# A change to a kernel

A Trainium2 kernel in raw Bass. Each change is traced through the code before it is run; then its result is given, and at the end why.

## The inputs

From the reference program:

~~~python
D_MODEL = 1024
BATCH = 1
SEQ = 1024
DEPTH = 1
DEC_BATCH = 8
DEC_SEQ = 4
PAST_LEN = 2048
PAGE_SIZE = 128
ATT_WIDTH = D_MODEL // 2
CONV_WIDTH = D_MODEL - ATT_WIDTH
DIFF_HEAD_DIM = 64
ATT_V_DIM = 2 * DIFF_HEAD_DIM
N_ATT_HEADS = ATT_WIDTH // ATT_V_DIM
IN_COLS = 3 * ATT_WIDTH + 2 * CONV_WIDTH
CONV_K = 31
N_BUCKETS = 32
MAX_DISTANCE = 128
N_MEM = 256
N_X_HEADS = 4
X_HEAD_DIM = D_MODEL // N_X_HEADS
D_FF = ((8 * D_MODEL + 3 * 256 - 1) // (3 * 256)) * 256
Q_BLOCK = 128
RMS_EPS = 1e-6
LN_EPS = 1e-5
ATT_SCALE = DIFF_HEAD_DIM ** -0.5
X_SCALE = X_HEAD_DIM ** -0.5
kernel_name = "hymba_diffattn_conformer_step"
~~~

The reference program's inputs, by name, type and shape:

~~~text
x_prompt: float32 [1, 1024, 1024]
x_sample: float32 [8, 4, 1024]
mem_prompt: float32 [1, 256, 1024]
cache_k: float32 [1, 160, 128, 4, 128]
cache_v: float32 [1, 160, 128, 4, 128]
state_conv: float32 [1, 8, 30, 512]
cache_mem_k: float32 [1, 8, 256, 4, 256]
cache_mem_v: float32 [1, 8, 256, 4, 256]
page_table: int32 [8, 16]
rel_bias_table: float32 [32, 4]
norm_mix_pre: float32 [1, 1024]
norm_mix_post: float32 [1, 1024]
w_in: float32 [1, 1024, 2560]
lambda_q1: float32 [1, 64]
lambda_k1: float32 [1, 64]
lambda_q2: float32 [1, 64]
lambda_k2: float32 [1, 64]
subln_g: float32 [1, 128]
dw_w: float32 [1, 31, 512]
dw_b: float32 [1, 512]
conv_ln_g: float32 [1, 512]
conv_ln_b: float32 [1, 512]
beta_att: float32 [1, 512]
beta_conv: float32 [1, 512]
w_out: float32 [1, 1024, 1024]
norm_x_pre: float32 [1, 1024]
norm_x_post: float32 [1, 1024]
w_xq: float32 [1, 1024, 1024]
w_xk: float32 [1, 1024, 1024]
w_xv: float32 [1, 1024, 1024]
w_xo: float32 [1, 1024, 1024]
norm_ffn_pre: float32 [1, 1024]
norm_ffn_post: float32 [1, 1024]
w_gate: float32 [1, 1024, 2816]
w_up: float32 [1, 1024, 2816]
w_down: float32 [1, 2816, 1024]
~~~

## The kernel

This version passes the check below. Parts that the changes do not touch are left out, as marked.

~~~python
import math
from contextlib import ExitStack
import numpy as np
import concourse.bass as bass
from concourse import mybir
F32 = mybir.dt.float32
F32R = mybir.dt.float32r
I32 = mybir.dt.int32
ALU = mybir.AluOpType
ACT = mybir.ActivationFunctionType
AX = mybir.AxisListType
ds = bass.ds
P = 128
D = 1024
# ... lines 15 to 17 left out
T = TP + TS
KT = D // P
CHUNK = T // 3
NH = 4
CT = 4
CK = 31
# ... lines 24 to 27 left out
QT = TP // P
ROWS = 8
SC = DB * NH * ROWS
SCALE = 64 ** -0.5
XSCALE = 256 ** -0.5
# ... lines 33 to 43 left out
TILE0 = {k: 2 * v for k, v in PAIR0.items()}
# ... lines 45 to 67 left out
def hymba_step(nc, io):
    ctx = ExitStack()
    with ctx:
        def sem(name):
            return ctx.enter_context(nc.semaphore(name))
        base = (nc.sbuf_base + 31) // 32 * 32
        XB = KT * T * 4
        R1, R2A, R2B, R3 = base, base + 2 * XB, base + 3 * XB, base + 4 * XB
        RW = R3 + XB
        RC = RW + 32768
        TB4 = T * 4
        def at(name, shape, dt, off):
            return nc.alloc_sbuf_tensor_at(name, shape, dt, offset=off)
        XH = at("XH", [P, KT, T], F32R, R1)
        XL = at("XL", [P, KT, T], F32R, R1 + XB)
        H = at("H", [P, KT, T], F32, R2A)
        QK = at("QK", [P, KT, T], F32, R2A)
# ... lines 85 to 88 left out
        WH = [at(f"WH{i}", [P, 8, P], F32R, RW + 16384 + 4096 * i) for i in range(2)]
        WL = [at(f"WL{i}", [P, 8, P], F32R, RW + 24576 + 4096 * i) for i in range(2)]
        IDENT = at("IDENT", [P, P], F32, RC)
        ONES = at("ONES", [P, P], F32, RC + 512)
        VECS = at("VECS", [P, 72], F32, RC + 1024)
        DW = at("DW", [P, 128], F32, RC + 1312)
        SMALL = at("SMALL", [P, 128], F32, RC + 1824)
        BIAST = at("BIAST", [P, NH, 256], F32, RC + 2336)
# ... lines 97 to 107 left out
        DWROWS = at("DWROWS", [CK * CT, P], F32, R1 + 512)
# ... lines 109 to 113 left out
        XIN = [at(f"XIN{i}", [P, D], F32, R3 + 4096 * i) for i in range(4)]
        XSIN = at("XSIN", [TS, D], F32, R3 + 16384)
        GP = at("GP", [P, CT, CK - 1 + TP], F32, R2B)
        GS = at("GS", [P, CT, DB, CK - 1 + DS], F32, R2B + 16864)
# ... lines 118 to 120 left out
        VTOK = at("VTOK", [P, QT, 512], F32, R3)
        CY = at("CY", [P, CT, T], F32, R3 + 16384)
        PT = at("PT", [P, P], I32, R2B + 21216 + 2 * TB4)[64:65, :]
        OTHER = at("OTHER", [TS, DB], F32, RC + 1824 + 352)
        VS = at("VS", [P, NH, TS], F32, R3 + 33280)
        OSB = at("OSB", [P, P], F32, R3 + 33280)
        PG = at("PG", [P, PAGES, 512], F32, R1)
        SD = at("SD", [P, 2, PAGES * P], F32, R1 + 32768)
        CNEW = at("CNEW", [P, CT, TS], F32, R1 + 36864)
# ... lines 130 to 139 left out
            u = [at(f"{tag}t{i}", [P, T], F32, off2 + TB4 * i) for i in range(2)]
            return t + u
        N0 = [None] + [at(f"N0{i}", [P, T], F32, R3 + 20480 + TB4 * i) for i in range(3)] \
            + [at(f"N0t{i}", [P, T], F32, R2B + 21216 + TB4 * i) for i in range(2)]
# ... lines 144 to 149 stand in the diff
        MH = at("MH", [P, KT, NMEM], F32R, R1)
        ML = at("ML", [P, KT, NMEM], F32R, R1 + 8192)
        VMT = at("VMT", [P, KT, NMEM], F32, R1 + 16384)
        KMTOK = at("KMTOK", [P, 2, D], F32, R1 + 24576)
# ... lines 154 to 164 left out
        PS = ctx.enter_context(nc.psum_tensor("PS", [P, 8, 512], F32))
# ... lines 166 to 168 left out
        EPS, LEPS = SMALL[:, 0:1], SMALL[:, 1:2]
        NLAM = SMALL[:, 2:3]
        LAMW = SMALL[0:1, 4:12]
        GATT = SMALL[:, 12:16]
# ... lines 173 to 180 left out
        XNM = [SMALL[:, 52 + 4 * i:56 + 4 * i] for i in range(2)]
        XSUM = [SMALL[:, 60 + 4 * i:64 + 4 * i] for i in range(2)]
        XRS = [SMALL[:, 68 + 4 * i:72 + 4 * i] for i in range(2)]
        XMXS, XNMS, XSUMS, XRSS = (SMALL[:, 76 + i:77 + i] for i in range(4))
        def vec(name, i=0):
            c = VROW[name] + i
            return VECS[:, c:c + 1]
        def bc3(ps_first):
            return PS[:, ps_first:ps_first + 3, 0:CHUNK]
# ... lines 190 to 198 left out
        def tok3(ap):
            return ap.rearrange("p (c n) -> p c n", c=3)
# ... lines 201 to 208 left out
        ones_ok = sem("ones_ok")
# ... lines 210 to 229 left out
        in_hi = sem("in_hi")
        in_lo = sem("in_lo")
        IN = {"mix": 0, "out": KT, "x": 2 * KT, "xo": 3 * KT, "ffn": 4 * KT}
        OF = {"mix": n_mix, "x": n_x, "ffn": n_ffn}
        glu_done = sem("glu_done")
        conv_step = sem("conv_step")
# ... lines 236 to 254 left out
        p_done = sem("p_done")
        rsum = sem("rsum")
        w_ok = sem("w_ok")
        w_turned = sem("w_turned")
        wt_ok = sem("wt_ok")
        pv_done = sem("pv_done")
# ... lines 261 to 274 left out
        sm_a = sem("sm_a")
        sm_p = sem("sm_p")
        v_used = sem("v_used")
        dec_v = sem("dec_v")
# ... lines 279 to 284 stand in the diff
        YN = {"out": 0, "xo": KT, "d2": 2 * KT}
        mem_in = sem("mem_in")
        mem_turned = sem("mem_turned")
        mem_hi = sem("mem_hi")
# ... lines 289 to 314 left out
        e_taken = sem("e_taken")
        e_out = [sem(f"e_out{i}") for i in range(2)]
        block = ctx.enter_context(nc.Block())
        SET_BVEC, SET_ALL = 7, 12
# ... lines 319 to 326 stand in the diff
        def _(sp):
            def pair_in(p, slot, halves, first=False):
                if not first:
                    sp.wait_ge(split_done, 2 * p - 2 + AHEAD_RAW)
                for dst, src in halves:
                    sp.dma_start(dst, src).then_inc(raw_landed[slot], 16)
            def columns(w, slot, col):
                rows = w.rearrange("(k p) n -> p k n", p=P)
                kt = w.shape[0] // P
                return [(RAW[slot][:, a:b, :], rows[:, a:b, ds(col, 256)])
                        for a, b in ((0, kt // 2), (kt // 2, kt))]
# ... lines 338 to 363 left out
            sp.wait_ge(tile_done, TILE0["out"] + AHEAD)
            sp.wait_ge(pt_in, 16)
            n_pages = io["cache_k"].shape[1]
            def page_in(cache, b, j):
                page = sp.value_load(PT[:, ds(PAGES * b + j, 1)], min_val=0, max_val=n_pages - 1)
                src = cache[0].rearrange("n s h d -> n s (h d)")[ds(page, 1), :, :].rearrange("n s d -> (n s) d")
                sp.dma_start(PG[:, j, :], src).then_inc(pg_in[j], 16)
# ... lines 371 to 406 left out
        def _(pool):
            def store(dst, src, s=outs):
                pool.dma_start(dst, src).then_inc(s, 16)
            pool.memset(IDENT[:, :], 0.0).then_inc(ident_ok, 1)
            pool.memset(ONES[:, :], 1.0).then_inc(ones_ok, 1)
# ... lines 412 to 414 left out
            pool.memset(GP[:, :, 0:CK - 1], 0.0).then_inc(ones_ok, 1)
            pool.memset(EPS, RMS_EPS).then_inc(ones_ok, 1)
            pool.memset(LEPS, LN_EPS).then_inc(ones_ok, 1)
            pool.wait_ge(set_v, SET_BVEC)
            pool.dma_start(bD, BVEC[:, :].unsqueeze(1).to_broadcast([NH, P, 384])).then_inc(bvec_out, 16)
# ... lines 420 to 480 left out
            pool.wait_ge(tile_done, TILE0["xo"] + AHEAD)
# ... lines 482 to 487 left out
            pool.wait_ge(psum_free, TILE0["xo"] + AHEAD)
# ... lines 489 to 518 left out
        def _(act):
            def copy(dst, src, **kw):
                return act.activation(dst, src, ACT.Copy, **kw)
            def load(dst, src, s=rows_in):
                act.dma_start(dst, src).then_inc(s, 16)
            act.sem_inc(psum_free, AHEAD)
            for name, key in (("norm_mix_pre", "mix_pre"), ("norm_mix_post", "mix_post"),
                              ("norm_x_pre", "x_pre"), ("norm_x_post", "x_post"),
                              ("norm_ffn_pre", "ffn_pre"), ("norm_ffn_post", "ffn_post"),
                              ("subln_g", "subln"), ("dw_b", "dw_b"), ("conv_ln_g", "ln_g"),
                              ("conv_ln_b", "ln_b"), ("beta_att", "b_att"), ("beta_conv", "b_conv")):
# ... lines 530 to 542 left out
            with act.Fori(0, 2) as i:
                for j in range(4):
                    act.wait_ge(x_turned, 4 * i + j + 1)
                    copy(H[:, 0:4, ds(512 * i + P * j, P)], PS[:, 2 * j, :].rearrange("p (k t) -> p k t", t=P))\
                        .then_inc(x_taken_a, 1)
            act.wait_ge(x_turned, QT + 1)
            copy(H[:, :, TP:T], PS[:, 0, 0:KT * TS].rearrange("p (k t) -> p k t", t=TS)).then_inc(x_taken_a, 1)
            def root(dst, src, s, width=D, eps=EPS):
                act.activation(dst, src, ACT.Sqrt, scale=1.0 / width, bias=eps).then_inc(s, 1)
            def pre_norm(norm, scratch, joined=True):
# ... lines 553 to 560 left out
                root(tok3(r[:, :]), bc3(3), norm["root"])
                for k in range(KT):
                    act.wait_ge(norm["scaled"], k + 1)
                    copy(XH[:, k, :], pr[k % 2][:, :]).then_inc(in_hi, 1)
            def post_norm(norm, scratch):
                act.wait_ge(norm["y_summed"], 1)
                root(tok3(scratch[0][:, :]), bc3(0), norm["y_root"])
            act.wait_ge(x_taken_v, QT)
            act.wait_ge(x_taken_a, QT + 1)
            act.wait_ge(ones_ok, 4)
# ... lines 571 to 576 stand in the diff
                act.wait_ge(glu_done, 2 * i)
                copy(tok3(ST[0][:, :]), bc3(0)).then_inc(psum_free, 1)
                act.wait_ge(tile_done, t0 + 2 * i + 2 + AHEAD)
                act.activation(tok3(ST[1][:, :]), bc3(3), ACT.Sigmoid).then_inc(psum_free, 1)
            act.wait_ge(glu_done, 2 * CT)
            act.wait_ge(h_spilled, 16)
            with act.Fori(0, NH // 2) as i:
                for s in range(2):
                    t = 8 + 2 * i + s
                    act.wait_ge(tile_done, t0 + t + 1 + AHEAD)
                    copy(tok3(ST[s][:, :]), bc3(3 * s)).then_inc(kv_staged, 1)
                    copy(tok3(QK[:, ds(2 * i + s, 1), :].rearrange("p a t -> p (a t)")), bc3(3 * s))\
# ... lines 589 to 591 left out
                    copy(KTOK[:, :, :].rearrange("p (a i) d -> p a (i d)", a=2), PS[:, 6:8, :]).then_inc(kv_taken, 1)
            with act.Fori(0, NH // 2) as i:
                for s in range(2):
                    t = 12 + 2 * i + s
                    act.wait_ge(tile_done, t0 + t + 1 + AHEAD)
                    copy(tok3(ST[s][:, :]), bc3(3 * s)).then_inc(kv_staged, 1)
                    copy(VS[:, ds(2 * i + s, 1), :].rearrange("p a t -> p (a t)"),
                         PS[:, 3 * s + 2, CHUNK - TS:CHUNK]).then_inc(psum_free, 1)
                    act.wait_ge(kv_turned, NH + 2 * i + s + 1)
                    copy(VTOK[:, :, ds(256 * i + P * s, P)],
                         PS[:, 6:8, :].rearrange("p a (i d) -> p (a i) d", d=P)).then_inc(kv_taken, 1)
            with act.Fori(0, NH // 2) as i:
                for s in range(2):
                    act.wait_ge(tile_done, t0 + 16 + 2 * i + s + 1 + AHEAD)
                    copy(tok3(QK[:, ds(NH + 2 * i + s, 1), :].rearrange("p a t -> p (a t)")), bc3(3 * s))\
                        .then_inc(psum_free, 1)
            act.wait_ge(new_turned, 1)
            copy(KNEW[:, :], PS[0:TS, 6, :]).then_inc(new_taken, 1)
            copy(VNEW[:, :], PS[0:TS, 7, :]).then_inc(new_taken, 1)
            act.wait_ge(conv_turned, 1)
            copy(CTOK[0:CK - 1, 0, :], PS[0:CK - 1, 6, :]).then_inc(conv_taken, 1)
            copy(CTOK[:, 1, :], PS[0:TS, 7, :]).then_inc(conv_taken, 1)
            def att_exp(h, qb, m):
# ... lines 615 to 617 left out
                act.activation(PB[r][:, m, 0:n], PSF[:, TP * m:TP * m + n], ACT.Exp, bias=NMX2[r][:, m:m + 1],
                               scale=SCALE, accum_out=SUM2[r][:, m:m + 1]).then_inc(p_done, 1)
            def att_take(h, qb):
                s = slot(h, qb)
                for g, (a, b) in enumerate(groups(qb)):
                    act.wait_ge(w_turned, group0(h, qb) + g + 1)
                    if g == 0:
                        act.wait_ge(pv_done, s)
                    copy(WT[:, a:b, :].rearrange("p a t -> p (a t)"), PS[:, 4, 0:P * (b - a)]).then_inc(wt_ok, 1)
                act.wait_ge(pv_done, s + 1)
                act.wait_ge(rsum, s + 1)
                act.wait_ge(o_turned, s)
                copy(OSB[:, :], PS[:, 5, 0:P], scale=RS2[qb % 2][:, 0:1]).then_inc(o_ok, 1)
            def half_pages(batch, half, a, b):
                for j in range(a, b):
                    act.wait_ge(k_turned, PAGES * batch + 8 * half + j + 1)
                    copy(KTS[j % 2][:, :], PS[:, 6 + j % 2, :]).then_inc(k_taken, 1)
# ... lines 635 to 646 left out
            for src, sums in ((SD, DSUM), (SNR, DSUMN)):
                for g in range(2):
                    act.activation(src[:, g, :], src[:, g, :], ACT.Exp, bias=DNM[:, g:g + 1], scale=SCALE,
                                   accum_out=sums[:, g:g + 1]).then_inc(sm_a, 1)
            for c in range(8):
                act.wait_ge(sm_p, 2 + c)
                copy(SD[:, c // 4, 512 * (c % 4):512 * (c % 4) + 512], PS[:, 6 + c % 2, :]).then_inc(sm_a, 1)
            with act.Fori(2, NH) as h:
                for qb in reversed(range(QT)):
                    if qb < QT - 1:
                        att_take(h, qb + 1)
                    for m in range(2):
                        att_exp(h, qb, m)
# ... lines 660 to 688 stand in the diff
                    for s in range(2):
                        n = 2 * i + s
                        act.wait_ge(y_added, YN[name] + n)
                        act.wait_ge(tile_done, t1 + n + 1 + AHEAD)
                        act.activation(tok3(TA[:, :]), bc3(3 * s), ACT.Square).then_inc(y_squared, 1)
                        copy(tok3(Y[:, ds(n, 1), :].rearrange("p a t -> p (a t)")), bc3(3 * s)).then_inc(psum_free, 1)
            act.wait_ge(outs, 16 * STORED_MIXER)
            take_y("out")
            for k in range(KT):
                act.wait_ge(mem_turned, k + 1)
                copy(MH[:, k, :], PS[:, 6 + k % 2, 0:NMEM]).then_inc(mem_hi, 1)
            post_norm(n_x, NM)
            t1 = TILE0["mem"]
            def mem_tile(i, s, dst):
                act.wait_ge(tile_done, t1 + i + s + 1 + AHEAD)
                copy(dst, PS[:, 3 * s, 0:NMEM]).then_inc(psum_free, 1)
# ... lines 705 to 708 left out
            for n in range(4):
                act.wait_ge(memkv_turned, n + 1)
                dst = KMTOK if n < 2 else VM
                copy(dst[:, n % 2, :].rearrange("p (a d) -> p a d", a=2), PS[:, 6:8, :]).then_inc(memkv_taken, 1)
# ... lines 713 to 715 left out
            t1 = TILE0["xq"]
            with act.Fori(0, KT // 2) as i:
                for s in range(2):
                    act.wait_ge(tile_done, t1 + 2 * i + s + 1 + AHEAD)
                    copy(tok3(Y[:, ds(2 * i + s, 1), :].rearrange("p a t -> p (a t)")), bc3(3 * s)).then_inc(psum_free, 1)
            act.wait_ge(psum_free, TILE0["xo"] + AHEAD)
            act.wait_ge(tile_done, TILE0["xo"] + AHEAD)
            act.wait_ge(mem_v_out, 16)
            def stage_query(q):
                copy(Q2S[q % 2][:, :, :], Y[:, :, P * q:P * q + P]).then_inc(q2_ok, 1)
            def cross_pair(i, last):
                for s in range(2):
                    q = 2 * i + s
                    act.wait_ge(x_negmax, q + 1)
                    for h in range(NH):
                        act.activation(XP[s][:, h, :], PSF[:, 1024 * s + NMEM * h:1024 * s + NMEM * (h + 1)], ACT.Exp,
                                       bias=XNM[s][:, h:h + 1], scale=XSCALE, accum_out=XSUM[s][:, h:h + 1])\
                            .then_inc(x_p, 1)
                    if not last:
                        act.wait_ge(xs_done, q + 1)
                        copy(Q2S[s][:, :, :], Y[:, :, ds(256 * i + 256 + P * s, P)]).then_inc(q2_ok, 1)
                    act.wait_ge(x_pt, q + 1)
                    copy(XPT[s][:, :, :].rearrange("p (a k) t -> p a (k t)", a=2), PS[:, 4:6, :]).then_inc(x_ptok, 1)
# ... lines 739 to 743 left out
            with act.Fori(0, DB) as b:
                for n in range(4):
                    act.wait_ge(ck_turned, 4 * b + n + 1)
                    copy(CKT[n % 2][:, :, :].rearrange("p a t -> p (a t)"), PS[:, 4 + n % 2, :]).then_inc(ck_taken, 1)
# ... lines 748 to 750 left out
            for k in range(KT):
                act.wait_ge(xsm_v, XSM_ALL)
                act.wait_ge(x_out, QT)
                copy(XH[:, k, :], Y[:, k, :]).then_inc(in_hi, 1)
# ... lines 755 to 758 left out
            for g, n in enumerate(GROUPS):
                t1 = TILE0[f"g{g}"]
                with act.Fori(0, n) as i:
                    act.wait_ge(tile_done, t1 + 2 * i + 1 + AHEAD)
                    act.wait_ge(psum_free, t1 + 2 * i + AHEAD)
                    act.activation(tok3(TA[:, :]), bc3(0), ACT.Silu).then_inc(psum_free, 1)
# ... lines 765 to 767 left out
                    copy(HH[:, ds(i, 1), :].rearrange("p a t -> p (a t)"), TB[:, :]).then_inc(hid_hi, 1)
# ... lines 769 to 775 left out
                if g == 2:
                    for n in range(KT):
                        act.wait_ge(psum_free, TILE0["d2"] + n + 1 + AHEAD)
# ... lines 779 to 789 left out
        def _(dve):
            def split_at(t_base, i4, v):
# ... lines 792 to 796 left out
                dve.tensor_copy(WH[v % 2][:, :, :], raw).then_inc(hi_done, 1)
# ... lines 798 to 802 left out
            for n in range(2):
                dve.tensor_tensor_reduce(LROWS[:, 2 * n, :], LROWS[:, 2 * n, :], LROWS[:, 2 * n + 1, :], 1.0, 0.0,
                                         ALU.mult, ALU.add, LAMW[:, n:n + 1]).then_inc(set_v, 1)
            dve.memset(TAB[NBUCKET:NBUCKET + 1, :], 1.0).then_inc(set_v, 1)
            dve.wait_ge(set_a, 1)
            dve.tensor_tensor(LAMW[:, 4:5], LAMW[:, 3:4], LAMW[:, 2:3], ALU.subtract).then_inc(set_v, 1)
            dve.wait_ge(set_v, 4)
            dve.tensor_scalar(LAMW[:, 5:6], LAMW[:, 4:5], -LAM_INIT, None, ALU.add).then_inc(set_v, 1)
# ... lines 811 to 815 left out
            dve.tensor_copy(DW[:, 0:CK * CT], PS[:, 6, P:P + CK * CT]).then_inc(set_v, 1)
# ... lines 817 to 822 left out
            dve.tensor_scalar(GATT, VECS[:, VROW["b_att"]:VROW["b_att"] + NH], vec("subln"), 1.0 - LAM_INIT,
                              ALU.mult, ALU.mult).then_inc(set_v, 1)
            for a in range(2):
                dve.wait_ge(set_pe, 5 + a)
                dve.tensor_copy(GS[:, :, 4 * a:4 * a + 4, 0:CK - 1],
                                PS[:, 4 - a, 0:480].rearrange("p (c b t) -> p c b t", c=CT, b=4)).then_inc(set_v, 1)
# ... lines 829 to 833 left out
            def pre_norm(name, scratch, gain):
                norm, first = OF[name], IN[name]
                r, pr = scratch[1], scratch[4:6]
                dve.wait_ge(norm["root"], 1)
                dve.reciprocal(r[:, :], r[:, :]).then_inc(inverse, 1)
                dve.wait_ge(inverse, {"mix": 1, "x": 3, "ffn": 5}[name])
                def low(k):
                    dve.wait_ge(in_hi, first + k + 1)
                    dve.tensor_tensor(XL[:, k, :], pr[k % 2][:, :], XH[:, k, :].bitcast(F32), ALU.subtract)\
                        .then_inc(in_lo, 1)
                for k in range(KT):
                    if k >= 2:
                        dve.wait_ge(in_lo, first + k - 1)
                    dve.scalar_tensor_tensor(out=pr[k % 2][:, :], in0=H[:, k, :], scalar=vec(gain, k), in1=r[:, :],
                                             op0=ALU.mult, op1=ALU.mult).then_inc(norm["scaled"], 1)
# ... lines 849 to 851 left out
            def post_norm(norm, scratch, gain, spills=16):
                r = scratch[0]
                dve.wait_ge(norm["y_root"], 1)
                dve.reciprocal(r[:, :], r[:, :]).then_inc(inverse, 1)
                dve.wait_ge(inverse, {"mix_post": 2, "x_post": 4, "ffn_post": 6}[gain])
                for k in range(KT):
                    dve.scalar_tensor_tensor(out=Y[:, k, :], in0=Y[:, k, :], scalar=vec(gain, k), in1=r[:, :],
                                             op0=ALU.mult, op1=ALU.mult).then_inc(norm["y_scaled"], 1)
                    for n in ([k - 1] if k % 2 == 0 and k else [k] if k == KT - 1 else []):
                        dve.wait_ge(norm["y_scaled"], n + 1)
                        dve.wait_ge(h_back, spills)
                        dve.tensor_tensor(H[:, n, :], H[:, n, :], Y[:, n, :], ALU.add).then_inc(norm["h_new_v"], 1)
# ... lines 864 to 866 left out
            with dve.Fori(0, CT // 2) as i:
                for s in range(2):
# ... lines 869 to 873 left out
                    dve.tensor_tensor(GP[:, ds(pair, 1), CK - 1:CK - 1 + TP].rearrange("p a t -> p (a t)"),
                                      a[:, 0:TP], b[:, 0:TP], ALU.mult).then_inc(glu_done, 1)
                    dve.tensor_tensor(GS[:, ds(pair, 1), :, CK - 1:CK - 1 + DS].rearrange("p a b t -> p (a b) t"),
                                      a[:, TP:T].rearrange("p (b t) -> p b t", t=DS),
                                      b[:, TP:T].rearrange("p (b t) -> p b t", t=DS), ALU.mult).then_inc(glu_done, 1)
            def conv(j):
                dve.wait_ge(conv_step, 8 * j)
                for c in range(CT):
                    w = DW[:, ds(CT * j + c, 1)]
                    dve.scalar_tensor_tensor(out=CY[:, c, 0:TP], in0=GP[:, c, ds(j, TP)], scalar=w,
                                             in1=CY[:, c, 0:TP], op0=ALU.mult, op1=ALU.add).then_inc(conv_step, 1)
# ... lines 885 to 891 stand in the diff
                    split_at(8, i, v + 2)
                    if v == 0:
                        conv(5 * i)
                    conv(5 * i + v + 1)
            def att_out(h, qb):
                s = slot(h, qb)
                dve.wait_ge(o_turned, s + 1)
                dve.tensor_copy(QK[:, ds(NH + h, 1), P * qb:P * qb + P].rearrange("p a t -> p (a t)"),
                                PS[:, 4, 0:P]).then_inc(att_ok, 1)
            def att_slot(h, qb, tap=None):
# ... lines 902 to 907 left out
                bias = BIAST[:, ds(h, 1), 256 - near:256].to_broadcast([P, 2, near])
                dve.tensor_tensor(sc[:, :, n - near:n], sc[:, :, n - near:n], bias, ALU.add).then_inc(slot_v, 1)
# ... lines 910 to 912 left out
                dve.tensor_scalar(NMX2[r], MX2[r], -SCALE, None, ALU.mult).then_inc(negmax, 1)
# ... lines 914 to 917 left out
                dve.wait_ge(p_done, 2 * s + 2)
                dve.reciprocal(RS2[r], SUM2[r]).then_inc(rsum, 1)
                dve.wait_ge(rsum, s + 1)
                dve.scalar_tensor_tensor(out=RAT[r], in0=SUM2[r][:, 0:1], scalar=NLAM, in1=RS2[r][:, 1:2],
                                         op0=ALU.mult, op1=ALU.mult).then_inc(slot_v, 1)
                dve.wait_ge(slot_v, 3 * s + 3)
                dve.scalar_tensor_tensor(out=PB[r][:, 0, 0:n], in0=PB[r][:, 1, 0:n], scalar=RAT[r],
                                         in1=PB[r][:, 0, 0:n], op0=ALU.mult, op1=ALU.add).then_inc(w_ok, 1)
# ... lines 926 to 951 left out
            dve.tensor_copy(B4[:, :, :], SB15[:, :, :, :].rearrange("p h j q -> p (h j q)").unsqueeze(1)
                            .to_broadcast([P, 4, NH * ROWS])).then_inc(sm_v, 1)
            for b in range(DB):
                for j in range(2):
                    v = SNEW[:, 32 * b:32 * b + 32].rearrange("p (h j q) -> p j h q", h=NH, j=2)[:, j, :, :]
                    x = dve.scalar_tensor_tensor(out=v, in0=v, scalar=OTHER[:, b:b + 1],
                                                 in1=NB[:, :, :].rearrange("p q h -> p h q"),
                                                 op0=ALU.add, op1=ALU.add)
# ... lines 960 to 963 left out
            dve.tensor_tensor(last, last, PS[:, 6, 0:P].unsqueeze(1).to_broadcast([P, 2, P]), ALU.add)\
# ... lines 965 to 967 left out
            dve.tensor_reduce(DMX, SD[:, :, :], AX.X, ALU.max).then_inc(sm_v, 1)
            dve.tensor_reduce(DMXN, SNR[:, :, :], AX.X, ALU.max).then_inc(sm_v, 1)
            dve.wait_ge(sm_v, 7)
# ... lines 971 to 976 stand in the diff
            dve.reciprocal(DRS, DSUM).then_inc(sm_v, 1)
            dve.wait_ge(sm_v, 11)
            dve.tensor_tensor(SNR[:, :, :], SNR[:, :, :], DRS.unsqueeze(2).to_broadcast([P, 2, TS]), ALU.mult)\
# ... lines 980 to 983 left out
            with dve.Fori(2, NH) as h:
# ... lines 985 to 992 left out
                dve.tensor_scalar(OB[:, :], PS[:, 7, :], DRS[:, ds(h - 2, 1)], None, ALU.mult).then_inc(ob_ok, 1)
# ... lines 994 to 1001 left out
            dve.tensor_tensor(PM[:, :], PM[:, :], PS[:, 6, 0:SC], ALU.add).then_inc(dec_v, 1)
            dve.wait_ge(dec_v, 1)
            o = PM[:, :].rearrange("p (b h j q) -> p h j b q", b=DB, h=NH, j=2)
            for h in range(NH):
# ... lines 1006 to 1036 stand in the diff
                dve.wait_ge(squares_zero, YN[name] // KT + 1)
                def tile(i, v, ahead):
                    if ahead:
                        split_at(t1, i, v + 2)
                    n = 4 * i + v
                    if accumulate:
                        dst = Y[:, ds(n, 1), :].rearrange("p a t -> p (a t)") if not isinstance(n, int) else Y[:, n, :]
                        dve.wait_ge(tile_done, t1 + n + 1 + AHEAD)
                        dve.tensor_tensor(tok3(dst), bc3(3 * (v % 2)), tok3(dst), ALU.add).then_inc(psum_free, 1)
                    dve.wait_ge(y_squared, YN[name] + n + 1)
                    dve.wait_ge(y_added, YN[name] + n)
                    dve.tensor_tensor(TB[:, :], TB[:, :], TA[:, :], ALU.add).then_inc(y_added, 1)
# ... lines 1049 to 1058 left out
            for k in range(KT):
                dve.wait_ge(mem_hi, k + 1)
                dve.tensor_tensor(ML[:, k, :], PS[:, 6 + k % 2, 0:NMEM], MH[:, k, :].bitcast(F32), ALU.subtract)\
                    .then_inc(mem_lo, 1)
            post_norm(n_x, NM, "mix_post")
            with dve.Fori(0, PAIRS["mem"] // 2) as i:
                for v in range(4):
                    split_at(TILE0["mem"], i, v + 2)
            dve.wait_ge(memkv_turned, 4)
            pre_norm("x", NM, "x_pre")
            with dve.Fori(0, PAIRS["xq"] // 2) as i:
                for v in range(4):
                    split_at(TILE0["xq"], i, v + 2)
            def cross_weights(q, s):
# ... lines 1073 to 1076 left out
                dve.tensor_scalar(XNM[s], XMX[s], -XSCALE, None, ALU.mult).then_inc(x_negmax, 1)
                dve.wait_ge(x_p, NH * q + NH)
                dve.reciprocal(XRS[s], XSUM[s]).then_inc(xq_v, 1)
                dve.wait_ge(xq_v, 2 * q + 2)
                dve.tensor_tensor(XP[s][:, :, :], XP[s][:, :, :], XRS[s].unsqueeze(2).to_broadcast([P, NH, NMEM]),
                                  ALU.mult).then_inc(x_pn, 1)
# ... lines 1083 to 1098 left out
            dve.tensor_scalar(XNMS, XMXS, -XSCALE, None, ALU.mult).then_inc(xsm_v, 1)
            dve.wait_ge(xsm_a, 1)
            dve.reciprocal(XRSS, XSUMS).then_inc(xsm_v, 1)
            dve.wait_ge(xsm_v, 3)
            dve.tensor_scalar(XS[:, :], XS[:, :], XRSS, None, ALU.mult).then_inc(xsm_v, 1)
# ... lines 1104 to 1114 left out
            for k in range(KT):
                dve.wait_ge(in_hi, IN["xo"] + k + 1)
                dve.tensor_tensor(XL[:, k, :], Y[:, k, :], XH[:, k, :].bitcast(F32), ALU.subtract).then_inc(in_lo, 1)
# ... lines 1118 to 1121 left out
            for g, n in enumerate(GROUPS):
                t1 = TILE0[f"g{g}"]
                assert t1 % 4 == 0
                def hidden(i, s, n0):
# ... lines 1126 to 1131 left out
                    dve.tensor_tensor(tok3(TB[:, :]), bc3(3), tok3(TA[:, :]), ALU.mult).then_inc(psum_free, 1)
                    dve.wait_ge(hid_hi, n0 + f + 1)
                    dve.tensor_tensor(HL[:, ds(f, 1), :].rearrange("p a t -> p (a t)"), TB[:, :],
                                      HH[:, ds(f, 1), :].rearrange("p a t -> p (a t)").bitcast(F32),
                                      ALU.subtract).then_inc(hid_lo, 1)
# ... lines 1137 to 1140 left out
                t1 = TILE0[f"d{g}"]
# ... lines 1142 to 1145 left out
                elif g == 1:
                    with dve.Fori(0, KT // 4) as i:
                        for v in range(4):
                            split_at(t1, i, v + 2)
                            dst = tok3(Y[:, ds(4 * i + v, 1), :].rearrange("p a t -> p (a t)"))
                            dve.wait_ge(tile_done, t1 + 4 * i + v + 1 + AHEAD)
                            dve.tensor_tensor(dst, bc3(3 * (v % 2)), dst, ALU.add).then_inc(psum_free, 1)
# ... lines 1153 to 1166 left out
        def _(pe):
            pe.sem_inc(tile_done, AHEAD)
            def turn(dst, src):
                k = src.shape[0]
                return pe.transpose(dst, src, IDENT[0:k, 0:k])
            def tile(t, u, xh, xl, kt=KT, chunks=3, width=CHUNK):
                pe.wait_ge(split_done, t + 1 + AHEAD_RAW)
                pe.wait_ge(psum_free, t + 1)
                for c in range(chunks):
                    cols = slice(width * c, width * c + width)
                    out = PS[:, 3 * u + c, 0:width]
                    for k in range(kt):
                        pe.matmul(out, WH[u][:, k, :], xh[:, k, cols], start=(k == 0), stop=False)
# ... lines 1180 to 1206 stand in the diff
                    for u in range(2):
                        tile(TILE0[name] + 2 * i + u, u, xh, xl, **kw)
            pe.wait_ge(ident_ok, 2)
            pe.wait_ge(ones_ok, 1)
            pe.wait_ge(rows_in, 16 * 20)
            turn(PS[:, 6, 0:NVEC], VROWS[:, :]).then_inc(set_pe, 1)
            turn(PS[:, 6, P:P + CK * CT], DWROWS[:, :]).then_inc(set_pe, 1)
# ... lines 1214 to 1220 left out
            pe.matmul(PS[:, 5, 32:33], ONES[0:1, :], LAMW[:, 5:6], start=True, stop=True).then_inc(set_pe, 1)
            pe.wait_ge(state_in, 32)
            for a in range(2):
                for c in range(CT):
# ... lines 1225 to 1240 left out
            def sum_over_channels(first, src, start, stop):
                for c in range(3):
                    mm = pe.matmul(PS[:, first + c, 0:CHUNK], ONES[:, :], src[:, CHUNK * c:CHUNK * c + CHUNK],
                                   start=start, stop=stop)
                return mm
            def pre_norm(norm, scratch):
                pe.wait_ge(x_taken_v, QT)
                for k in range(KT):
                    pe.wait_ge(norm["squared"], k + 1)
                    sum_over_channels(3, scratch[2 + k % 2], k == 0, k == KT - 1).then_inc(norm["summed"], 1)
            pre_norm(n_mix, N0)
            t0 = TILE0["in"]
            first_tile(t0, XH, XL, input_of("mix"))
# ... lines 1254 to 1285 left out
            def scores(h, qb):
# ... lines 1287 to 1289 left out
                pe.wait_ge(p_done, 2 * s)
# ... lines 1291 to 1296 left out
            def weigh(h, qb, pages_read=None):
# ... lines 1298 to 1301 left out
                def turn_group(g, a, b):
# ... lines 1303 to 1305 left out
                    x.then_inc(w_turned, 1)
# ... lines 1307 to 1320 left out
                x.then_inc(pv_done, 1)
# ... lines 1322 to 1366 left out
            pe.wait_ge(sm_v, 3)
            pe.wait_ge(k_taken, DB * PAGES)
            turn(PS[:, 6, 0:P], B4[:, :, :].rearrange("p b c -> p (b c)"))
# ... lines 1370 to 1375 stand in the diff
                    a = 512 * (c % 4) + P * k
                    x = turn(PS[:, 6 + c % 2, P * k:P * k + P], SD[:, c // 4, a:a + P])
                x.then_inc(sm_p, 1)
# ... lines 1379 to 1410 left out
                              SNEW[:, :].rearrange("p (b h r) -> p b h r", b=DB, h=NH)[:, :, h, :],
                              start=True, stop=True)
            x.then_inc(sm_p, 1)
# ... lines 1414 to 1429 stand in the diff
            pe.wait_ge(mem_in, 16)
            for k in range(KT):
                if k >= 2:
# ... lines 1433 to 1439 left out
            project("mem", MH, ML, chunks=1, width=NMEM)
            for n in range(4):
                src = KMT if n < 2 else VMT
                pe.wait_ge(psum_free, TILE0["xq"] + AHEAD)
                pe.wait_ge(memkv_taken, n)
                for k in range(KT):
                    x = turn(PS[:, 6 + k // 4, P * (k % 4):P * (k % 4) + P], src[:, k, P * (n % 2):P * (n % 2) + P])
                x.then_inc(memkv_turned, 1)
            pre_norm(n_x, NM)
            project("xq", XH, XL, input_of("x"))
            pe.wait_ge(memkv_taken, 4)
            pe.wait_ge(psum_free, TILE0["xo"] + AHEAD)
# ... lines 1452 to 1575 left out
~~~

## The check

Each version is built for the chip and then run in the instruction-level simulator with its race detector on. The run must end, and the outputs must be finite and agree with the reference within bounds. A version can fail by a data race, a semaphore race, a deadlock, NaN or inf, wrong values, a read of memory that it has not written, or a refusal by the build. The simulator fills memory that was never written with NaN and refuses most reads of bytes that still belong to an earlier tile. The race detector takes semaphore waits and drains, with what follows from them, as order. Queue order serves between TensorE's matmuls and transposes, except in the row-tile case below; on another engine it does not order a compute instruction's write after an earlier compute instruction's read, whatever the distance. It also counts as data races, when nothing orders them, two engines on one PSUM bank and 32-partition quadrant, reads included; two matmuls from different row tiles of one tiling mode into one bank and quadrant; and two Pool instructions in which different Q7 cores both read or both write the same 16 partitions, the cores being counted from each operand's start partition. A wait on an engine's compute instruction covers its earlier compute instructions. Most reads of SBUF or PSUM bytes last written under another tensor's name are refused, padding included.

## Change 1, to the kernel above

~~~diff
--- before.py
+++ after.py
@@ -144,6 +144,7 @@
         NM = norm_scratch("NM", R2B + 16384, RC + 2336)
         MG = [at(f"MG{i}", [P, T], F32, R2B + 21216 + TB4 * i) for i in range(2)] \
             + [at(f"MGt{i}", [P, T], F32, RC + 2336 + TB4 * i) for i in range(2)]
+        SEL = at("SEL", [P, NH, P], F32, R3)
         MRAW = at("MRAW", [P, 2, D], F32, R2B + 8192)
         KMT = at("KMT", [P, KT, NMEM], F32, R2B)
         VM = at("VM", [P, 2, D], F32, R2B + 8192)
@@ -279,6 +280,7 @@
         mg_a = sem("mg_a")
         mg_p = sem("mg_p")
         mg_v = sem("mg_v")
+        cy_ok = sem("cy_ok")
         squares_zero = sem("squares_zero")
         y_squared = sem("y_squared")
         y_added = sem("y_added")
@@ -319,8 +321,9 @@
         SM_NEG, SM_ALL = 9, 13
         SM_EXP, SM_TURNED = 4, 12
         DEC_ALL = 5
-        MG_H = 9
-        MG_DONE = MG_H + 3 * NH
+        MGP_VAR, MGP_HEAD, MGP_WIDE = 1, 1 + CT, 1 + CT + NH
+        MGA_ROOT, MGA_HEAD, MGA_ROOTH = CT + 1, CT + 1, CT + NH + 2
+        MGV_INV, MGV_INVH = CT + 1, 2 * CT + 2
         XSM_ALL = 9
         STORED_MIXER, OUT_STORES = 6, 7
         @block.sync
@@ -571,6 +574,9 @@
             act.wait_ge(set_v, SET_ALL)
             act.wait_ge(bvec_out, 16)
             pre_norm(n_mix, N0, joined=False)
+            act.wait_ge(ones_ok, 5)
+            for c in range(CT):
+                act.activation(CY[:, c, :], CY[:, c, :], ACT.Identity, bias=vec("dw_b", c)).then_inc(cy_ok, 1)
             t0 = TILE0["in"]
             with act.Fori(0, CT) as i:
                 act.wait_ge(tile_done, t0 + 2 * i + 1 + AHEAD)
@@ -660,29 +666,30 @@
                 att_take(h, 0)
             for c in range(CT):
                 act.wait_ge(mg_v, c + 1)
+                act.wait_ge(w_turned, 12 * NH)
                 if c >= 2:
-                    act.wait_ge(mg_p, 1 + c - 1)
+                    act.wait_ge(mg_p, MGP_VAR + c - 1)
                 act.activation(MG[c % 2][:, :], CY[:, c, :], ACT.Square).then_inc(mg_a, 1)
-            act.wait_ge(mg_p, 1 + CT)
+            act.wait_ge(mg_p, MGP_VAR + CT)
             root(tok3(MG[2][:, :]), bc3(3), mg_a, 512, LEPS)
-            for c in range(CT):
-                act.wait_ge(mg_v, CT + 1 + c + 1)
-                act.activation(CY[:, c, :], CY[:, c, :], ACT.Silu, scale=vec("ln_g", c), bias=vec("ln_b", c))\
-                    .then_inc(mg_a, 1)
             for h in range(NH):
                 act.wait_ge(dec_v, DEC_ALL)
                 act.wait_ge(att_ok, NH * QT)
                 if h >= 2:
-                    act.wait_ge(mg_p, 1 + CT + h - 1)
+                    act.wait_ge(mg_p, MGP_HEAD + h - 1)
                 act.activation(MG[h % 2][:, :], QK[:, NH + h, :], ACT.Square).then_inc(mg_a, 1)
-                act.wait_ge(mg_p, 1 + CT + h + 1)
-                if h >= 2:
-                    act.wait_ge(mg_v, MG_H + 3 * (h - 1))
-                root(tok3(MG[2 + h % 2][:, :]), bc3(3 * (h % 2)), mg_a, P)
-            for k in range(KT):
-                act.wait_ge(mg_v, MG_DONE)
-                src = QK[:, NH + k, :] if k < NH else CY[:, k - NH, :]
-                copy(XH[:, k, :], src).then_inc(in_hi, 1)
+            act.wait_ge(mg_p, MGP_HEAD + NH)
+            root(tok3(MG[3][:, :]), bc3(0), mg_a, P)
+            for c in range(CT):
+                act.wait_ge(mg_v, MGV_INV + c + 1)
+                act.activation(CY[:, c, :], CY[:, c, :], ACT.Silu, scale=vec("ln_g", c), bias=vec("ln_b", c))\
+                    .then_inc(mg_a, 1)
+            for c in range(CT):
+                act.wait_ge(mg_a, MGA_ROOTH + c + 1)
+                act.activation(XH[:, NH + c, :], CY[:, c, :], ACT.Identity, scale=vec("b_conv", c)).then_inc(in_hi, 1)
+            for h in range(NH):
+                act.wait_ge(mg_v, MGV_INVH + h + 1)
+                copy(XH[:, h, :], QK[:, NH + h, :]).then_inc(in_hi, 1)
             def take_y(name):
                 t1 = TILE0[name]
                 with act.Fori(0, KT // 2) as i:
@@ -885,7 +892,7 @@
                     y = CY[:, c, TP:T].rearrange("p (b t) -> p b t", t=DS)
                     dve.scalar_tensor_tensor(out=y, in0=GS[:, c, :, ds(j, DS)], scalar=w, in1=y,
                                              op0=ALU.mult, op1=ALU.add).then_inc(conv_step, 1)
-            dve.wait_ge(ones_ok, 5)
+            dve.wait_ge(cy_ok, CT)
             dve.wait_ge(glu_done, 2 * CT)
             with dve.Fori(0, 3) as i:
                 for v in range(4):
@@ -971,6 +978,11 @@
             dve.tensor_tensor(DMX, DMX, DMXN, ALU.max).then_inc(sm_v, 1)
             dve.wait_ge(sm_v, 8)
             dve.tensor_scalar(DNM, DMX, -SCALE, None, ALU.mult).then_inc(sm_v, 1)
+            dve.wait_ge(mg_p, 1)
+            dve.wait_ge(conv_step, 8 * CK)
+            for c in range(CT):
+                dve.scalar_tensor_tensor(out=tok3(CY[:, c, :]), in0=bc3(0), scalar=-1.0 / 512,
+                                         in1=tok3(CY[:, c, :]), op0=ALU.mult, op1=ALU.add).then_inc(mg_v, 1)
             dve.wait_ge(sm_a, SM_EXP)
             dve.tensor_tensor(DSUM, DSUM, DSUMN, ALU.add).then_inc(sm_v, 1)
             dve.wait_ge(sm_v, 10)
@@ -1006,31 +1018,31 @@
                 dve.scalar_tensor_tensor(out=QK[:, NH + h, TP:T].rearrange("p (b q) -> p b q", q=DS),
                                          in0=o[:, h, 1, :, :], scalar=NLAM, in1=o[:, h, 0, :, :],
                                          op0=ALU.mult, op1=ALU.add).then_inc(dec_v, 1)
-            dve.wait_ge(conv_step, 8 * CK)
-            for c in range(CT):
-                dve.tensor_scalar(CY[:, c, :], CY[:, c, :], vec("dw_b", c), None, ALU.add).then_inc(conv_step, 1)
-            dve.wait_ge(mg_p, 1)
-            for c in range(CT):
-                dve.wait_ge(conv_step, 8 * CK + c + 1)
-                x = dve.scalar_tensor_tensor(out=tok3(CY[:, c, :]), in0=bc3(0), scalar=-1.0 / 512,
-                                             in1=tok3(CY[:, c, :]), op0=ALU.mult, op1=ALU.add)
-                x.then_inc(mg_v, 1)
-            dve.wait_ge(mg_a, CT + 1)
+            dve.wait_ge(pv_done, NH * QT)
+            for h in range(NH):
+                dve.tensor_copy(SEL[:, h, :], IDENT[:, 32 * h:32 * h + 1].to_broadcast([P, P]))
+            dve.wait_ge(mg_a, MGA_ROOT)
             dve.reciprocal(MG[2][:, :], MG[2][:, :]).then_inc(mg_v, 1)
-            dve.wait_ge(mg_v, CT + 1)
+            dve.wait_ge(mg_v, MGV_INV)
             for c in range(CT):
                 dve.tensor_tensor(CY[:, c, :], CY[:, c, :], MG[2][:, :], ALU.mult).then_inc(mg_v, 1)
+            dve.wait_ge(mg_a, MGA_ROOTH)
+            dve.reciprocal(MG[3][:, :], MG[3][:, :]).then_inc(mg_v, 1)
+            def low_conv(c):
+                dve.wait_ge(in_hi, IN["out"] + c + 1)
+                dve.scalar_tensor_tensor(out=XL[:, NH + c, :], in0=CY[:, c, :], scalar=vec("b_conv", c),
+                                         in1=XH[:, NH + c, :].bitcast(F32), op0=ALU.mult, op1=ALU.subtract)\
+                    .then_inc(in_lo, 1)
+            for c in range(CT):
+                low_conv(c)
             for h in range(NH):
-                dve.wait_ge(mg_a, 2 * CT + 1 + 2 * (h + 1))
-                dve.reciprocal(MG[2 + h % 2][:, :], MG[2 + h % 2][:, :]).then_inc(mg_v, 1)
-                dve.wait_ge(mg_v, MG_H + 3 * h + 1)
-                dve.scalar_tensor_tensor(out=QK[:, NH + h, :], in0=QK[:, NH + h, :], scalar=GATT[:, h:h + 1],
-                                         in1=MG[2 + h % 2][:, :], op0=ALU.mult, op1=ALU.mult).then_inc(mg_v, 1)
-                dve.tensor_scalar(CY[:, h, :], CY[:, h, :], vec("b_conv", h), None, ALU.mult).then_inc(mg_v, 1)
-            for k in range(KT):
-                src = QK[:, NH + k, :] if k < NH else CY[:, k - NH, :]
-                dve.wait_ge(in_hi, IN["out"] + k + 1)
-                dve.tensor_tensor(XL[:, k, :], src, XH[:, k, :].bitcast(F32), ALU.subtract).then_inc(in_lo, 1)
+                dve.wait_ge(mg_p, MGP_WIDE + h + 1)
+                dve.scalar_tensor_tensor(out=tok3(QK[:, NH + h, :]), in0=bc3(3 * (h % 2)), scalar=GATT[:, h:h + 1],
+                                         in1=tok3(QK[:, NH + h, :]), op0=ALU.mult, op1=ALU.mult).then_inc(mg_v, 1)
+            for h in range(NH):
+                dve.wait_ge(in_hi, IN["out"] + CT + h + 1)
+                dve.tensor_tensor(XL[:, h, :], QK[:, NH + h, :], XH[:, h, :].bitcast(F32), ALU.subtract)\
+                    .then_inc(in_lo, 1)
             def add_y(name, last=False, accumulate=False):
                 t1 = TILE0[name]
                 dve.memset(TB[:, :], 0.0).then_inc(squares_zero, 1)
@@ -1180,27 +1192,28 @@
                         pe.matmul(out, WH[u][:, k, :], xl[:, k, cols], start=False, stop=False)
                         mm = pe.matmul(out, WL[u][:, k, :], xh[:, k, cols], start=False, stop=(k == kt - 1))
                 mm.then_inc(tile_done, 1)
-            def first_tile(t, xh, xl, arrives, kt=KT):
+            def first_tile(t, xh, xl, arrives, kt=KT, order=None):
                 pe.wait_ge(split_done, t + 1 + AHEAD_RAW)
                 pe.wait_ge(psum_free, t + 1)
-                for k in range(kt):
-                    arrives(k)
+                for n in range(kt):
+                    arrives(n)
+                    k = order[n] if order else n
                     for c in range(3):
                         cols = slice(CHUNK * c, CHUNK * c + CHUNK)
                         out = PS[:, c, 0:CHUNK]
-                        pe.matmul(out, WH[0][:, k, :], xh[:, k, cols], start=(k == 0), stop=False)
+                        pe.matmul(out, WH[0][:, k, :], xh[:, k, cols], start=(n == 0), stop=False)
                         pe.matmul(out, WH[0][:, k, :], xl[:, k, cols], start=False, stop=False)
-                        mm = pe.matmul(out, WL[0][:, k, :], xh[:, k, cols], start=False, stop=(k == kt - 1))
+                        mm = pe.matmul(out, WL[0][:, k, :], xh[:, k, cols], start=False, stop=(n == kt - 1))
                 mm.then_inc(tile_done, 1)
             def input_of(name):
                 def wait(k):
                     pe.wait_ge(in_hi, IN[name] + k + 1)
                     pe.wait_ge(in_lo, IN[name] + k + 1)
                 return wait
-            def project(name, xh, xl, arrives=None, **kw):
+            def project(name, xh, xl, arrives=None, order=None, **kw):
                 first = 0
                 if arrives is not None:
-                    first_tile(TILE0[name], xh, xl, arrives, **kw)
+                    first_tile(TILE0[name], xh, xl, arrives, order=order, **kw)
                     tile(TILE0[name] + 1, 1, xh, xl, **kw)
                     first = 1
                 with pe.Fori(first, PAIRS[name]) as i:
@@ -1370,6 +1383,11 @@
             for g in range(2):
                 x = turn(PS[:, 6, P + TS * g:P + TS * g + TS], SNEW[:, P * g:P * g + P])
             x.then_inc(sm_p, 1)
+            pe.wait_ge(p_done, 2 * 2 * QT)
+            pe.wait_ge(conv_step, 8 * CK)
+            for c in range(CT):
+                x = sum_over_channels(0, CY[:, c, :], c == 0, c == CT - 1)
+            x.then_inc(mg_p, 1)
             for c in range(8):
                 pe.wait_ge(sm_a, max(SM_EXP, SM_EXP + c - 1))
                 for k in range(4):
@@ -1414,16 +1432,21 @@
             pe.wait_ge(p_done, 2 * NH * QT)
             pe.wait_ge(att_ok, NH * QT)
             for c in range(CT):
-                pe.wait_ge(conv_step, 8 * CK + c + 1)
-                x = sum_over_channels(0, CY[:, c, :], c == 0, c == CT - 1)
-            x.then_inc(mg_p, 1)
-            for c in range(CT):
                 pe.wait_ge(mg_a, c + 1)
                 sum_over_channels(3, MG[c % 2], c == 0, c == CT - 1).then_inc(mg_p, 1)
             for h in range(NH):
-                pe.wait_ge(mg_a, 2 * CT + 1 + 2 * h + 1)
-                sum_over_channels(3 * (h % 2), MG[h % 2], True, True).then_inc(mg_p, 1)
-            project("out", XH, XL, input_of("out"))
+                pe.wait_ge(mg_a, MGA_HEAD + h + 1)
+                for c in range(3):
+                    x = pe.matmul(PS[32 * h:32 * h + 32, c, 0:CHUNK], ONES[:, 0:32],
+                                  MG[h % 2][:, CHUNK * c:CHUNK * c + CHUNK], start=True, stop=True)
+                x.then_inc(mg_p, 1)
+            for h in range(NH):
+                pe.wait_ge(mg_v, max(MGV_INVH, MGV_INVH + h - 1))
+                for c in range(3):
+                    x = pe.matmul(PS[:, 3 * (h % 2) + c, 0:CHUNK], SEL[:, h, :], MG[3][:, CHUNK * c:CHUNK * c + CHUNK],
+                                  start=True, stop=True)
+                x.then_inc(mg_p, 1)
+            project("out", XH, XL, input_of("out"), order=list(range(NH, KT)) + list(range(NH)))
             def post_norm(norm, name):
                 pe.wait_ge(y_added, YN[name] + KT)
                 sum_over_channels(0, TB, True, True).then_inc(norm["y_summed"], 1)
~~~

### Trace

1. Hunks in order.
 - SEL: new name, [P, 4, 128] F32 at R3 (2048 bytes, under VTOK).
 - `cy_ok`: new semaphore.
 - Constants: MG_H/MG_DONE give way to MGP_*, MGA_*, MGV_*.
 - ACT, early: after `ones_ok` 5, adds `dw_b` into CY, four `cy_ok`.
 - ACT, merge: squares, one root for variance (MG[2]), head squares, one root for all heads (MG[3]), Silu, then XH[4..7], then XH[0..3].
 - DVE: conv start waits `cy_ok`; mean subtraction moved up beside the decode softmax (banks 0-2).
 - DVE, merge: SEL copies, reciprocals, `low_conv`, head products from PSUM, XL[0..3].
 - PE: `first_tile` and `project` take `order`; the mean sum moves up; head sums go to four quadrants of banks 0-2; SEL broadcasts to banks 0-2 / 3-5; the first "out" tile contracts k = 4..7, 0..3.

2. Sizes: T = 1056, CHUNK = 352, TB4 = 4224, QT = 8. CHUNK is under 512, so each chunk fits a bank. SEL's 2048 bytes lie inside VTOK's 16384. DVE waits `pv_done, NH * QT` = 32 before writing SEL, so the PV reads are over. SEL copies carry no increment, but PE waits `mg_v` 10, posted by a later DVE instruction, which covers them. That closes SEL's write before read.

3. Early CY bias. CY is memset on Pool, apparently the fifth `ones_ok`; that line is left out. ACT now waits for it before the GLU tiles. Could Pool's memset depend on the GLU? The printed lines do not show its waits, so this stays open. The DVE order is sound: `dve.wait_ge(cy_ok, CT)` precedes the first tap.

4. Moved mean. The printed conv loop runs taps 0..14 (5 per trip, 3 trips), leaving 16, matching the 16 slots of heads 0 and 1; the tap lines are left out. PE waits `p_done` 32, so ACT's reads of banks 0-3 for those heads are over. PE sums CY, `mg_p` = 1; DVE waits that before overwriting CY, `mg_v` 1..4. Do later scores for heads 2 and 3 overwrite banks 0-2 before DVE reads the mean? The PE waits on `sm_v` that follow are left out. Open, not counted.

5. Counts.
 - mg_p: mean 1, variance 2..5, heads 6..9, wide 10..13; constants 1, 5, 9 agree.
 - mg_a: squares 1..4, root 5, head squares 6..9, root 10, Silu 11..14; MGA_ROOT 5, MGA_HEAD 5, MGA_ROOTH 10 agree.
 - mg_v: subtract 1..4, reciprocal 5, products 6..9, reciprocal 10, head products 11..14; MGV_INV 5 and MGV_INVH 10 agree.
 Each semaphore has one incrementing engine.

6. ACT squares. c = 0 waits `mg_v` 1 and `w_turned` 48; c = 2 waits `mg_p` 2, so the sum over MG[0] is done. Head squares: h = 0 follows the wait on `mg_p` 5, h = 2 waits 6, h = 3 waits 7. MG[0] and MG[1] are safe against PE. The first squares no longer follow `dec_v`; what decode data shares MG's bytes is left out.

7. Head sums. `PS[32 * h:32 * h + 32, c, 0:CHUNK]` with ONES[:, 0:32]: h = 0..3 gives starts 0, 32, 64, 96, legal column tiles by the Trainium skill's TensorE page, and every operand uses all 128 rows, so no different row tiles meet. Each start clears only its own bank and quadrant. Root to MG[3] waits `mg_p` 9, so all 128 partitions are written first. SEL[k, h, m] is 1 only at k = 32h, so each broadcast gives row 32h. The arithmetic holds.

8. Wide products. PE h = 0 (banks 0-2) and h = 1 (banks 3-5) wait `mg_v` 10: root reads are finished. h = 2 waits 11, so DVE has read head 0. h = 3 waits 12, so DVE has read head 1. DVE's head 2 product reads `bc3(3 * (h % 2))` = banks 0-2 and posts `mg_v` 13; head 3 reads 3-5 and posts 14. The four broadcasts are protected among themselves.

9. What follows on PE is `project("out", ...)`, whose `first_tile` writes `out = PS[:, c, 0:CHUNK]`, c = 0..2: the very banks of head 2. Is there a wait for `mg_v` 13? The last PE wait on mg_v is 12. Remaining waits:
 - `split_done`: the printed DVE loop `split_at(8, i, v + 2)` reaches 8 + 8 + 3 + 2 = 21, the first two "out" tiles, long before.
 - `psum_free, t + 1`: the "out" tiles release it only in `take_y`, later; earlier tiles already paid for t.
 - `arrives(0)`: `in_hi` >= 9 and `in_lo` >= 9.

10. Who satisfies 9? With the new order n = 0 is k = 4. ACT posts `in_hi` 9..12 from the conv copies, which need only `mg_a` 11..14. DVE posts `in_lo` 9..12 in `low_conv`, and the loop `for c in range(CT): low_conv(c)` stands before the head-product loop. So all four values are posted before DVE's head 0 product. They say nothing about head 2.

11. By hand: DVE finishes head 1, `mg_v` 12. PE, already past broadcast 2 (`mg_p` 12), issues broadcast 3 into banks 3-5, then finds all waits for k = 4 met and starts a matmul with start=True into bank 0. Meanwhile DVE is reading banks 0-2 for head 2. The pair is unordered, on one bank in all quadrants, and the matmul may overwrite the broadcast scale. The Trainium skill's PSUM page says the hardware does not arbitrate such a meeting. Only n = 4 (k = 0, `in_lo` 13) follows the head products, too late for n = 0..3.

12. Could the version before have the same gap? There the first k was copied after MG_DONE, so every DVE merge instruction that posts `mg_v` preceded `in_hi` 9. The reorder removed that cover.

13. Remaining places: `low_conv` reads XH after `in_hi` and writes XL = CY·b_conv − XH, right. XH's writes follow `dec_v` and `att_ok` waits on ACT. The head product has one PSUM input, legal on DVE. XL[h] waits `in_hi` 13..16. All close.

14. Weighing: the unordered read of banks 0-2 by DVE for head 2 against PE's first "out" matmul follows from printed lines on every schedule. The open items of steps 3, 4 and 6 rest on unseen lines and rank below. The forecast is a data race on a PSUM bank.

Verdict before the run: it fails with a data race (chance of passing: 5 in 100).

### Result

The version failed with a data race.

~~~text
PsumBankConflict: PSUM bank conflict (core 0): DVE READ(PS) and the earlier PE WRITE(PS) both use PSUM bank 0, partitions 0-31, and nothing orders them: the earlier instruction is PE instruction #3317 and engine DVE is only synchronized with PE instructions through #3302.
Prior Instruction I-9611 :  PE Matmult out=[dt.float32@PS_set:[[4096, 128], [1, 352]]] in=[dt.float32r@XH_49_set+5280:[[8448, 128], [1, 352]], dt.float32r@WL0_60_set+640:[[1024, 128], [1, 128]]] start_tensor_calc=False stop_tensor_calc=False tile_size=(128, 128) tile_position=(0, 0) 
Current Instruction I-5936 : DVE TensorScalarPtr wait:S[mg_p]>=12 out=[dt.float32@QK_52_set+6336:[[8448, 128], [1, 1056]]] in=[dt.float32@PS_set:[[4096, 128], [512, 3], [1, 352]], dt.float32@SMALL_66_set+14:[[128, 128], [1, 1]], dt.float32@QK_52_set+6336:[[8448, 128], [1, 1056]]] op0=AluOpType.mult reverse0=False op1=AluOpType.mult reverse1=False apply_transpose=False is_tensor_scalar_addr=False is_scalar_tensor_tensor=True is_tensor_tensor_scan=False negate_second_output=False  update:S[mg_v]++1
~~~

## Trying a fix

Step 11 found this: DVE's read is head 2's product (`mg_p` >= 12, `SMALL` column 14), and PE #3317 is k = 5's `WL` matmul into bank 0, beyond #3302. A repair needs `mg_v` 13 before `first_tile`; its later `in_lo` waits cover banks 3-5 for `tile`.

~~~diff
--- before.py
+++ after.py
@@ -1447,4 +1447,5 @@
                                   start=True, stop=True)
                 x.then_inc(mg_p, 1)
+            pe.wait_ge(mg_v, MGV_INVH + NH - 1)
             project("out", XH, XL, input_of("out"), order=list(range(NH, KT)) + list(range(NH)))
             def post_norm(norm, name):
~~~

The new wait is for 10 + 4 - 1 = 13, posted by head 2's product, so DVE has left banks 0-2 before the first start. It cannot deadlock: that product needs `mg_p` 12, already issued by PE. Head 3 may still read banks 3-5, which `first_tile` leaves alone; `in_lo` 13 follows it before the second tile. The reordered contraction stays. The main remaining risk is a left-out wait later on that assumed the old order of merge completions. Chance of passing: 88 in 100.

The patched version passed the check.

The pass confirms that the wait for `mg_v` 13 closes the reported pair, and the check reports no second fault; the patched version was not run on a chip. The patch cures the fault, with no more order than this bank layout needs. It gives up the overlap of head 2's product with the k = 4..7 matmuls. The new order of contraction stays, and head 3's product may still overlap them.

## Why change 1 failed

The deciding rule is that accesses of two engines to one PSUM bank and quadrant must be ordered. It stands in the message and in the Trainium skill's PSUM page. Before the change, the wait on `MG_DONE` ahead of the first k protected these banks, and DVE took the head scales from SBUF.

A chip is exposed too: the k = 4 matmul with `start` overwrites head 2's scale if it runs first, and an overlap is a hardware error. A chip was not run.

The trace in hindsight. The forecast was right. Steps 9 to 11 decided it, and they hold: the last `mg_v` wait is max(10, 10 + 3 - 1) = 12, head 2 posts 13, and k = 4..7 need only `in_hi` and `in_lo` 9 to 12.

Steps 3, 4 and 6 left doubts on unprinted lines: the CY memset, the later scores against the mean, and decode data under MG. The patched version keeps those lines and passed, so the simulator does not object to them. Step 9 rests on the unprinted body of `split_at` and the unprinted `PAIR0`, from which `TILE0` is made, for its waits being met early.

To carry over. When a contraction is reordered so that its first inputs are ready earlier, recheck every earlier reader of its PSUM banks: find the wait on the matmul engine that covers the last read, not just the waits among the preceding matmuls.
